# A change to a kernel

A Trainium2 kernel in Tile. Each change is traced through the code before it is run; then its result is given, and at the end why.

## The inputs

From the reference program:

~~~python
D_MODEL = 2048
BATCH = 1
SEQ = 512
DEPTH = 2
MIX = D_MODEL
D_MLA = MIX // 2
D_CONV = MIX - D_MLA
N_HEADS = 8
NOPE_DIM = 128
ROPE_DIM = 64
V_DIM = D_MLA // N_HEADS
QK_DIM = NOPE_DIM + ROPE_DIM
Q_LORA = 512
KV_LORA = 256
ROPE_THETA = 10000.0
Q_BLOCK = 128
CONV_K = 31
IN_COLS = Q_LORA + KV_LORA + ROPE_DIM + D_MLA + 2 * D_CONV + D_CONV
EPS = 1e-6
kernel_name = "hybrid_mla_conformer_conv_headgroups"
_drawn_inputs = setup_inputs
def setup_inputs(seed: int = 0) -> dict:
    key = jax.random.key(seed)
    ks = jax.random.split(key, 24)
    f32 = jnp.float32
    def w(k, shape, fan_in):
        return jax.random.normal(k, shape, f32) * (fan_in ** -0.5)
    def gain(k, shape):
        return 1.0 + 0.05 * jax.random.normal(k, shape, f32)
    def small(k, shape):
        return 0.02 * jax.random.normal(k, shape, f32)
    x = jax.random.normal(ks[0], (BATCH, SEQ, D_MODEL), f32)
    c = jax.random.normal(ks[1], (BATCH, D_MODEL), f32)
    offsets = jax.random.randint(ks[2], (BATCH, 1), 0, 1024, dtype=jnp.int32)
    positions = offsets + jnp.arange(SEQ, dtype=jnp.int32)[None, :]
    return {
        'x': x,
        'c': c,
        'positions': positions,
        'ada_w': w(ks[3], (DEPTH, D_MODEL, 3 * D_MODEL), D_MODEL),
        'ada_b': small(ks[4], (DEPTH, 3 * D_MODEL)),
        'norm_g': gain(ks[5], (DEPTH, D_MODEL)),
        'w_in': w(ks[6], (DEPTH, D_MODEL, IN_COLS), D_MODEL),
        'q_lat_g': gain(ks[7], (DEPTH, Q_LORA)),
        'w_q_up': w(ks[8], (DEPTH, Q_LORA, N_HEADS * QK_DIM), Q_LORA),
        'kv_lat_g': gain(ks[9], (DEPTH, KV_LORA)),
        'w_kv_up': w(ks[10], (DEPTH, KV_LORA, N_HEADS * (NOPE_DIM + V_DIM)), KV_LORA),
        'q_norm_g': gain(ks[11], (DEPTH, QK_DIM)),
        'k_norm_g': gain(ks[12], (DEPTH, QK_DIM)),
        'glu_b': small(ks[13], (DEPTH, 2 * D_CONV)),
        'dw_w': w(ks[14], (DEPTH, CONV_K, D_CONV), CONV_K),
        'dw_b': small(ks[15], (DEPTH, D_CONV)),
        'conv_ln_g': gain(ks[16], (DEPTH, D_CONV)),
        'conv_ln_b': small(ks[17], (DEPTH, D_CONV)),
        'w_pw': w(ks[18], (DEPTH, D_CONV, D_CONV), D_CONV),
        'b_pw': small(ks[19], (DEPTH, D_CONV)),
        'w_out': w(ks[20], (DEPTH, MIX, D_MODEL), MIX),
    }
def setup_inputs(seed=0):
    import zlib
    import numpy as np
    out = dict(_drawn_inputs(seed))
    spreads = {}
    factors = {'ada_b': 3.003,
     'q_lat_g': 8.0,
     'kv_lat_g': 4.418,
     'q_norm_g': 8.0,
     'k_norm_g': 8.0,
     'glu_b': 8.0,
     'dw_b': 6.359,
     'conv_ln_g': 3.281,
     'conv_ln_b': 8.0,
     'b_pw': 6.014}
    for name, (base, spread) in spreads.items():
        noise = np.random.default_rng([zlib.crc32(name.encode()), seed]).standard_normal(out[name].shape)
        drawn = base * np.exp(spread * noise) if base else spread * noise
        out[name] = __import__('jax').numpy.asarray(drawn.astype(out[name].dtype))
    for name, factor in factors.items():
        out[name] = (out[name] * factor).astype(out[name].dtype)
    return out
~~~

## The kernel

This version passes the check below.

~~~python
import math
from contextlib import ExitStack
import concourse.bass as bass
import concourse.tile as tile
from concourse import mybir
from concourse.masks import make_identity
from concourse._compat import with_exitstack
F32 = mybir.dt.float32
F32R = mybir.dt.float32r
I32 = mybir.dt.int32
AF = mybir.ActivationFunctionType
ALU = mybir.AluOpType
AX = mybir.AxisListType
P = 128
S = 512
D = 2048
KC = D // P
NT = S // P
DEPTH = 2
H = 8
DC = 1024
NCC = DC // P
CK = 31
EPS = 1e-6
QKD = 192
SCALE = 1.0 / math.sqrt(QKD)
MASKV = -(2.0 ** 100)
TWO_PI = 2.0 * math.pi
C1 = 6.28125
C2 = float.fromhex("0x1.fb4p-10")
C3 = TWO_PI - C1 - C2
MAGIC = 12582912.0
VOFF = {}
_o = 0
NA = 64
for _n, _w in (("ada_b", 48), ("norm_g", 16), ("qlg", 4), ("kvlg", 2), ("qng", 1), ("kng", 1), ("krg", 1),
               ("krs", 1), ("qrg", 1), ("qrs", 1),
               ("glu_v", 8), ("glu_g", 8), ("dw_b", 8), ("lng", 8), ("lnb", 8), ("bpw", 8), ("dw", 8 * CK)):
    VOFF[_n] = _o
    _o += _w
NV = _o
@with_exitstack
def hybrid_trunk(ctx, tc, xT, c, pos, invf, vec, adaT, w_s, w_t, w_kr, w_q, w_kv, w_pw, w_o, outT):
    nc = tc.nc
    V, A, T = nc.vector, nc.scalar, nc.tensor
    cp = ctx.enter_context(tc.tile_pool(name="cp", bufs=1))
    lp = ctx.enter_context(tc.tile_pool(name="lp", bufs=2))
    wp = ctx.enter_context(tc.tile_pool(name="wp", bufs=2))
    big = ctx.enter_context(tc.tile_pool(name="big", bufs=22))
    mid = ctx.enter_context(tc.tile_pool(name="mid", bufs=1))
    pp = ctx.enter_context(tc.tile_pool(name="pp", bufs=2, space=bass.MemoryType.PSUM))
    dp = ctx.enter_context(tc.tile_pool(name="dp", bufs=1, space=bass.MemoryType.DRAM))
    x1d = dp.tile([KC, P, S], F32, tag="x1d", name="x1d")
    cd = dp.tile([NCC // 2, P, 2, S], F32, tag="cd", name="cd")
    uid = [0]
    def nm(s):
        uid[0] += 1
        return f"{s}_{uid[0]}"
    def r4(n):
        return big.tile([P, 2, S], F32R, tag="r4", name=nm(n))
    def r4f(n):
        return big.tile([P, 2, S], F32, tag="r4", name=nm(n))
    def f2(n, tag="t", bufs=2, pool=None):
        if tag == "t":
            return tmp[0].tile([P, S], F32, tag=tag, bufs=tmp[1], name=nm(n))
        return (pool or mid).tile([P, S], F32, tag=tag, bufs=bufs, name=nm(n))
    tmp = [None, 0]
    def use_tmp(pool, bufs):
        tmp[0], tmp[1] = pool, bufs
    NM, NU = 13, 3
    WENG = SENG = nc.gpsimd
    AENG = V
    F0 = (1.5, .75, 1, 1.5, 1)
    F1 = (2, 1, 1, 2, 1)
    VBUD = 5.0
    NB = {'mm': 1, 'up': 2, 's': 2, 'pz': 2, 'cv': 1}
    def psum(tag, n):
        return pp.tile([P, S], F32, tag=tag, bufs=NB[tag], name=nm(n))
    WT = ['mm', 'up', 'up']
    wtn = [0]
    def wpsum(n):
        wtn[0] += 1
        return psum(WT[wtn[0] % len(WT)], n)
    def f(ap):
        return ap.bitcast(F32)
    def ms(n):
        return f2(n, "m", NM)
    phase = ExitStack()
    sp = phase.enter_context(tc.tile_pool(name="sp", bufs=1))
    use_tmp(sp, 3)
    ident = cp.tile([P, P], F32, tag="ident", name="ident")
    make_identity(nc, ident)
    ones = cp.tile([P, P], F32, tag="ones", name="ones")
    V.memset(ones, 1.0)
    identr = cp.tile([P, P], F32R, tag="identr", name="identr")
    A.copy(out=identr, in_=ident)
    maskf = f2("maskf")[:, 0:P]
    V.memset(maskf, 0.0)
    nc.gpsimd.affine_select(out=maskf, in_=maskf, compare_op=ALU.is_ge, fill=MASKV, base=0,
                            pattern=[[-1, P]], channel_multiplier=1)
    maskr = cp.tile([P, P], F32R, tag="maskr", name="maskr")
    A.copy(out=maskr, in_=maskf)
    halves = cp.tile([P, 2], F32, tag="halves", name="halves")
    V.memset(halves, 0.0)
    V.memset(halves[0:64, 0:1], 1.0)
    V.memset(halves[64:128, 1:2], 1.0)
    cosT = cp.tile([P, S], F32, tag="cosT", name="cosT")
    sinT = cp.tile([P, S], F32, tag="sinT", name="sinT")
    def rope_tables():
        posi = sp.tile([P, S], I32, tag="t", bufs=3, name="posi")
        nc.sync.dma_start(out=posi, in_=pos.partition_broadcast(P))
        iv = cp.tile([P, 1], F32, tag="iv", name="iv")
        nc.sync.dma_start(out=iv, in_=invf)
        ang, rd = f2("ang"), f2("rd")
        V.tensor_copy(out=ang, in_=posi)
        V.tensor_scalar(out=ang, in0=ang, scalar1=iv, scalar2=None, op0=ALU.mult)
        V.tensor_scalar(out=rd, in0=ang, scalar1=1.0 / TWO_PI, scalar2=MAGIC, op0=ALU.mult, op1=ALU.add)
        V.tensor_scalar(out=rd, in0=rd, scalar1=MAGIC, scalar2=None, op0=ALU.subtract)
        for cc in (C1, C2, C3):
            V.scalar_tensor_tensor(out=ang, in0=rd, scalar=-cc, in1=ang, op0=ALU.mult, op1=ALU.add)
        V.tensor_scalar(out=ang, in0=ang, scalar1=3.1415925, scalar2=-3.1415925, op0=ALU.min, op1=ALU.max)
        A.activation(out=sinT, in_=ang, func=AF.Sin)
        for p0 in (0, 64):
            V.tensor_scalar(out=sinT[p0:p0 + 32], in0=sinT[p0:p0 + 32], scalar1=-1.0, scalar2=None, op0=ALU.mult)
        V.tensor_scalar(out=rd, in0=ang, scalar1=-1.0, scalar2=None, op0=ALU.mult)
        V.tensor_max(out=rd, in0=rd, in1=ang)
        V.tensor_scalar(out=rd, in0=rd, scalar1=-1.0, scalar2=math.pi / 2, op0=ALU.mult, op1=ALU.add)
        A.activation(out=cosT, in_=rd, func=AF.Sin)
    def rsqrt_small(x, y, t):
        V.tensor_scalar(out=y.bitcast(I32), in0=x.bitcast(I32), scalar1=-0.5, scalar2=1597463007.0,
                        op0=ALU.mult, op1=ALU.add)
        cc = 1.0
        for it in range(3):
            if it == 0:
                V.tensor_mul(out=t, in0=y, in1=x)
            else:
                V.scalar_tensor_tensor(out=t, in0=y, scalar=cc, in1=x, op0=ALU.mult, op1=ALU.mult)
            V.tensor_mul(out=t, in0=t, in1=y)
            V.scalar_tensor_tensor(out=y, in0=t, scalar=-3.0, in1=y, op0=ALU.add, op1=ALU.mult)
            cc *= 0.25
        V.tensor_scalar(out=y, in0=y, scalar1=-0.125, scalar2=None, op0=ALU.mult)
    def token_sums(sq, rhs=None):
        ps = psum("pz", "st")
        rhs = ones[0:sq.shape[0], 0:1] if rhs is None else rhs
        w = rhs.shape[1]
        for i in range(NT):
            T.matmul(out=ps[:, i * w:(i + 1) * w], lhsT=sq[:, i * P:(i + 1) * P], rhs=rhs, start=True, stop=True)
        return ps[:, 0:NT] if w == 1 else ps[:, 0:NT * w].rearrange("p (i w) -> p i w", w=w)
    def token_bc(v):
        dg = f2("dg")
        dgv = dg.rearrange("p (i d) -> p i d", i=NT)
        V.tensor_mul(out=dgv, in0=ident.unsqueeze(1).to_broadcast([P, NT, P]),
                     in1=v.unsqueeze(2).to_broadcast([P, NT, P]))
        pb = psum("pz", "stb")
        for i in range(NT):
            T.matmul(out=pb[:, i * P:(i + 1) * P], lhsT=ones, rhs=dgv[:, i], start=True, stop=True)
        return pb
    def token_rsqrt_bc(sqsum, n, out):
        sm = lp.tile([P, 3, NT], F32, tag="sm", name=nm("sm"))
        V.tensor_scalar(out=sm[:, 0], in0=token_sums(sqsum), scalar1=1.0 / n, scalar2=EPS, op0=ALU.mult, op1=ALU.add)
        rsqrt_small(sm[:, 0], sm[:, 1], sm[:, 2])
        A.copy(out=out, in_=token_bc(sm[:, 1]))
    def load_w(src, a, b):
        raw = wp.tile([P, 1024], F32, tag="raw", bufs=3, name=nm("raw"))
        rawv = raw[:, :a * b].rearrange("p (a b) -> p a b", a=a)
        nc.sync.dma_start(out=rawv, in_=src)
        return rawv
    def split_w(rawv, eng):
        a, b = rawv.shape[1:]
        hi = wp.tile([P, 512], F32R, tag="hi", bufs=4, name=nm("hi"))
        lo = wp.tile([P, 512], F32R, tag="lo", bufs=4, name=nm("lo"))
        hiv = hi[:, :a * b].rearrange("p (a b) -> p a b", a=a)
        lov = lo[:, :a * b].rearrange("p (a b) -> p a b", a=a)
        A.copy(out=hiv, in_=rawv)
        i = eng.tensor_tensor(out=lov, in0=rawv, in1=f(hiv), op=ALU.subtract)
        if eng is nc.gpsimd:
            tc.keep_in_program_order(i)
        return hiv, lov
    def mm3(ps, whi, wlo, mhi, mlo, start, stop):
        T.matmul(out=ps, lhsT=whi, rhs=mhi, start=start, stop=False)
        T.matmul(out=ps, lhsT=whi, rhs=mlo, start=False, stop=False)
        T.matmul(out=ps, lhsT=wlo, rhs=mhi, start=False, stop=stop)
    def wtile(ps, src, mov, starts, eng):
        for k0 in starts:
            raw = load_w(src[:, k0:k0 + 8, :], 8, P)
            for q in (0, 4):
                hi, lo = split_w(raw[:, q:q + 4], eng)
                for k in range(4):
                    m = mov[k0 + q + k]
                    mm3(ps, hi[:, k], lo[:, k], m[:, 0], m[:, 1], k0 == starts[0] and q + k == 0,
                        k0 == starts[-1] and q + k == 7)
            yield
    bgq = []
    def bg(budget):
        while bgq and budget > 0:
            cost, fn = bgq.pop(0)
            fn()
            budget -= cost
    avec, lvec, mods = [], [None], []
    for l in range(DEPTH):
        t = lp.tile([P, NA], F32, tag="avec", name=nm("avec"))
        nc.sync.dma_start(out=t, in_=vec[l, :, 0:NA])
        avec.append(t)
        mods.append(lp.tile([P, 48], F32, tag="mod", name=nm("mod")))
    def vv(l, n, j=0, w=1):
        o = VOFF[n] + j
        return avec[l][:, o:o + w] if o < NA else lvec[0][:, o - NA:o - NA + w]
    class Gemv:
        def __init__(self, pool, bufs):
            self.pool, self.bufs = pool, bufs
            self.cb = pool.tile([P, D], F32, tag="cb", bufs=1, name=nm("cb"))
            nc.sync.dma_start(out=self.cb, in_=c.partition_broadcast(P))
            A.activation(out=self.cb, in_=self.cb, func=AF.Silu)
        def block(self, l, b):
            t = self.pool.tile([P, D], F32, tag="ada", bufs=self.bufs, name=nm("ada"))
            nc.sync.dma_start(out=t, in_=adaT[l, b])
            V.tensor_tensor_reduce(out=t, in0=t, in1=self.cb, scale=1.0, scalar=vv(l, "ada_b", b),
                                   op0=ALU.mult, op1=ALU.add, accum_out=mods[l][:, b:b + 1])
    def shift(l, j):
        return mods[l][:, j:j + 1]
    def gs(l, j):
        return mods[l][:, 16 + j:17 + j]
    def gate(l, j):
        return mods[l][:, 32 + j:33 + j]
    def make_gs(l, j, w=1):
        sl = mods[l][:, 16 + j:16 + j + w]
        V.scalar_tensor_tensor(out=sl, in0=sl, scalar=1.0, in1=vv(l, "norm_g", j, w), op0=ALU.add, op1=ALU.mult)
    def make_h(l, j, x, rstd):
        h = r4("h")
        V.tensor_mul(out=x, in0=x, in1=rstd)
        A.activation(out=x, in_=x, func=AF.Identity, bias=shift(l, j), scale=gs(l, j))
        A.copy(out=h[:, 0], in_=x)
        V.tensor_sub(out=h[:, 1], in0=x, in1=f(h[:, 0]))
        return h
    def square_sum(acc, x, j):
        if j == 0:
            A.activation(out=acc, in_=x, func=AF.Square)
        else:
            sq = f2("sq")
            A.activation(out=sq, in_=x, func=AF.Square)
            V.tensor_add(out=acc, in0=acc, in1=sq)
    def first_x():
        xs = []
        acc = ms("acc")
        for j in range(0, KC, 2):
            t = r4f("x")
            nc.sync.dma_start(out=t, in_=xT[j:j + 2].rearrange("k p t -> p k t"))
            for e in range(2):
                square_sum(acc, t[:, e], j + e)
                xs.append(t[:, e])
        return xs, acc
    def layer(l, xs, acc):
        last = l == DEPTH - 1
        lvec[0] = lp.tile([P, NV - NA], F32, tag="lvec", bufs=1, name=nm("lvec"))
        nc.sync.dma_start(out=lvec[0], in_=vec[l, :, NA:NV])
        vt = lambda n, j=0, w=1: vv(l, n, j, w)
        rstd = ms("rstd")
        token_rsqrt_bc(acc, D, rstd)
        tags = [t for t in ("up", "mm", "s", "pz", "cv") for _ in range(NB[t])]
        def chunk(tiles, src, hj, start, stop):
            raw = load_w(src, 8, P)
            for q in (0, 4):
                hi, lo = split_w(raw[:, q:q + 4], SENG)
                for n in range(4):
                    mm3(tiles[q + n], hi[:, n], lo[:, n], hj[:, 0], hj[:, 1], start, stop)
        def w_first(j):
            return w_s[l, j].rearrange("p (a b) -> p a b", a=8)
        h, part = [], [None] * H
        if l == 0:
            g = Gemv(sp, 3)
            def modulated(j):
                g.block(0, 16 + j)
                make_gs(0, j)
                g.block(0, j)
                h.append(make_h(0, j, xs[j], rstd))
            mg = [psum(t, "z") for t in tags]
            for j in range(8):
                modulated(j)
                chunk(mg, w_t[l, 0:H, :, j, :].rearrange("a p b -> p a b"), h[j], j == 0, j == 7)
            for n in range(H):
                part[n] = ms("part")
                (A.copy if n % 2 else V.tensor_copy)(out=part[n], in_=mg[n])
            first = [psum(t, "z") for t in tags]
            for j in range(8):
                modulated(j + 8)
                chunk(first, w_first(j), h[j], j == 0, False)
            for j in range(8, KC):
                chunk(first, w_first(j), h[j], False, j == KC - 1)
        else:
            first = [psum(t, "z") for t in tags]
            for j in range(KC):
                h.append(make_h(l, j, xs[j], rstd))
                chunk(first, w_first(j), h[j], j == 0, j == KC - 1)
        phase.close()
        ap = phase.enter_context(tc.tile_pool(name=f"ap{l}", bufs=1))
        use_tmp(ap, 2)
        sstat = lp.tile([P, 3, 2, NT], F32, tag="sstat", name=nm("sstat"))
        lat = []
        sacc = [f2("qss", "pr", 2, ap), f2("kvss", "pr", 2, ap)]
        for n in range(6):
            z = first[n]
            gcol = vt("qlg", n) if n < 4 else vt("kvlg", n - 4)
            t = r4("lat")
            A.activation(out=t[:, 0], in_=z, func=AF.Copy, scale=gcol)
            V.scalar_tensor_tensor(out=t[:, 1], in0=z, scalar=gcol, in1=f(t[:, 0]), op0=ALU.mult, op1=ALU.subtract)
            square_sum(sacc[n // 4], z, n % 4)
            lat.append(t)
        lat_q, lat_kv = lat[:4], lat[4:]
        mout = [None] * H
        u_tiles = [None] * NCC
        glub = lp.tile([P, 8], F32, tag="glub", name=nm("glub"))
        V.tensor_scalar(out=glub, in0=vt("glu_g", 0, 8), scalar1=0.5, scalar2=None, op0=ALU.mult)
        def mg_tile(j):
            z = psum("mm", "mg")
            yield from wtile(z, w_t[l, j], h, (0, 8) if part[j] is None else (8,), WENG)
            if part[j] is not None:
                V.tensor_add(out=part[j], in0=z, in1=part[j])
                z = part[j]
            m = part[j] if part[j] is not None else ms("mg")
            th = f2("mth")
            A.activation(out=th, in_=z, func=AF.Tanh, scale=0.5)
            V.scalar_tensor_tensor(out=m, in0=th, scalar=1.0, in1=z, op0=ALU.add, op1=ALU.mult)
            mout[j] = m
        def glu_gate(j, zg):
            u = mid.tile([P, S + CK - 1], F32, tag="u", bufs=NU, name=nm("u"))
            V.memset(u[:, 0:CK - 1], 0.0)
            A.activation(out=u[:, CK - 1:], in_=zg, func=AF.Tanh, scale=0.5, bias=glub[:, j:j + 1])
            V.tensor_scalar(out=u[:, CK - 1:], in0=u[:, CK - 1:], scalar1=0.5, scalar2=0.5, op0=ALU.mult, op1=ALU.add)
            u_tiles[j] = u
        def glu_val(j, zv):
            u = u_tiles[j]
            V.scalar_tensor_tensor(out=u[:, CK - 1:], in0=zv, scalar=vt("glu_v", j), in1=u[:, CK - 1:],
                                   op0=ALU.add, op1=ALU.mult)
        csum = ms("csum")
        def conv_ops(j):
            u = u_tiles[j]
            box = []
            def tap(k):
                w = vt("dw", j * CK + k)
                if k == 0:
                    box.append(psum("cv", "cv"))
                    V.tensor_scalar(out=box[0], in0=u[:, 0:S], scalar1=w, scalar2=vt("dw_b", j),
                                    op0=ALU.mult, op1=ALU.add)
                else:
                    if k == CK - 1:
                        box.append(mid.tile([P, S], F32, tag="co", bufs=1, name=nm("co")))
                    V.scalar_tensor_tensor(out=box[-1], in0=u[:, k:k + S], scalar=w, in1=box[0],
                                           op0=ALU.mult, op1=ALU.add)
            def end():
                o = box[1]
                nc.sync.dma_start(out=cd[j // 2, :, j % 2], in_=o)
                if j == 0:
                    A.copy(out=csum, in_=o)
                else:
                    V.tensor_add(out=csum, in0=csum, in1=o)
            bgq.extend((0.6, lambda k=k: tap(k)) for k in range(CK))
            bgq.append((0.6, end))
        def conv_tile(j):
            for fn, is_gate in ((glu_gate, 1), (glu_val, 0)):
                z = psum("mm", "z")
                yield from wtile(z, w_t[l, 8 + 2 * (j - 1) + is_gate], h, (0, 8), WENG)
                fn(j, z)
            conv_ops(j)
        glu_gate(0, first[7])
        glu_val(0, first[6])
        conv_ops(0)
        def filler():
            for j in range(H):
                yield from mg_tile(j)
                if 2 <= j:
                    yield from conv_tile(j - 1)
            yield from conv_tile(7)
        filling = filler()
        due = [0]
        def fill(n):
            due[0] += n
            while due[0] >= 1:
                due[0] -= 1
                if next(filling, 0) is None:
                    bg(VBUD)
        FA, FB, FC, FD, FE = F0 if l == 0 else F1
        kz = psum("mm", "kz")
        for k0 in (0, 8):
            raw = load_w(w_kr[l, :, k0:k0 + 8, :], 8, 64)
            for q in (0, 4):
                cb = wp.tile([P, 4, P], F32R, tag="hi", bufs=4, name=nm("krw"))
                A.copy(out=cb[:, :, 0:64], in_=raw[:, q:q + 4])
                V.tensor_sub(out=cb[:, :, 64:128], in0=raw[:, q:q + 4], in1=f(cb[:, :, 0:64]))
                for k in range(4):
                    kk = k0 + q + k
                    if kk:
                        T.matmul(out=kz[0:64], lhsT=cb[:, k, 0:64], rhs=h[kk][:, 1], start=False, stop=False)
                    T.matmul(out=kz, lhsT=cb[:, k, :], rhs=h[kk][:, 0], start=kk == 0, stop=kk == KC - 1)
                    if kk == 0:
                        T.matmul(out=kz[0:64], lhsT=cb[:, k, 0:64], rhs=h[kk][:, 1], start=False, stop=False)
        fill(FA)
        rlat = lp.tile([P, 2, NT], F32, tag="rlat", name=nm("rlat"))
        rlat2 = lp.tile([P, 2, NT], F32, tag="rlat2", name=nm("rlat2"))
        for q, n in ((0, 512), (1, 256)):
            V.tensor_scalar(out=sstat[:, 0, q], in0=token_sums(sacc[q]), scalar1=1.0 / n, scalar2=EPS,
                            op0=ALU.mult, op1=ALU.add)
        rsqrt_small(sstat[:, 0], rlat, sstat[:, 2])
        V.tensor_mul(out=rlat2, in0=rlat, in1=rlat)
        V.tensor_mul(out=sstat[:, 1, 1], in0=sstat[:, 0, 1], in1=rlat[:, 1])
        def rotate(x, n, g, gs, out):
            sw = f2("sw")
            for p0 in range(0, n, 64):
                A.copy(out=sw[p0:p0 + 32], in_=x[p0 + 32:p0 + 64])
                A.copy(out=sw[p0 + 32:p0 + 64], in_=x[p0:p0 + 32])
            V.scalar_tensor_tensor(out=out[0:n], in0=x[0:n], scalar=g[0:n], in1=cosT[0:n], op0=ALU.mult, op1=ALU.mult)
            V.scalar_tensor_tensor(out=sw[0:n], in0=sw[0:n], scalar=gs[0:n], in1=sinT[0:n], op0=ALU.mult, op1=ALU.mult)
            V.tensor_add(out=out[0:n], in0=out[0:n], in1=sw[0:n])
        krs = lp.tile([P, NT], F32, tag="krs", name=nm("krs"))
        RK = ap.tile([P, 2, S], F32R, tag="RK", name=nm("RK"))
        k1, k2 = f2("k1"), f2("k2")
        A.copy(out=k2[0:64], in_=kz[64:128])
        V.tensor_add(out=k1[0:64], in0=kz[0:64], in1=k2[0:64])
        ksq = f2("ksq")
        A.activation(out=ksq[0:64], in_=k1[0:64], func=AF.Square)
        V.tensor_copy(out=krs, in_=token_sums(ksq[0:64]))
        kr = f2("kr", "kfb", 2, ap)
        rotate(k1, 64, vt("krg"), vt("krs"), kr)
        V.tensor_mul(out=kr[0:64], in0=token_bc(sstat[:, 1, 1])[0:64], in1=kr[0:64])
        for p0 in (0, 64):
            A.copy(out=RK[p0:p0 + 64, 0], in_=kr[0:64])
            V.tensor_sub(out=RK[p0:p0 + 64, 1], in0=kr[0:64], in1=f(RK[0:64, 0]))
        def split_evac(z, g, tag, n):
            t = ap.tile([P, 2, S], F32R, tag=tag, bufs=2, name=nm(n))
            A.activation(out=t[:, 0], in_=z, func=AF.Copy, scale=g)
            V.scalar_tensor_tensor(out=t[:, 1], in0=z, scalar=g, in1=f(t[:, 0]), op0=ALU.mult, op1=ALU.subtract)
            return t
        def up_pair(p):
            pst = lp.tile([P, 5, NT, 4], F32, tag="pst", name=nm("pst"))
            qst, kst, ms_, y, t = (pst[:, q] for q in range(5))
            def square_stat(z, dst, rows=slice(0, P)):
                sq = f2("sq")
                A.activation(out=sq[rows], in_=z[rows], func=AF.Square)
                return sq
            raw = load_w(w_kv[l, p], 8, P)
            hi, lo = split_w(raw[:, 0:4], AENG)
            KT = []
            for e in range(2):
                z = psum("up", "kz")
                for k in range(2):
                    n = 2 * e + k
                    mm3(z, hi[:, n], lo[:, n], lat_kv[k][:, 0], lat_kv[k][:, 1], k == 0, k == 1)
                KT.append(split_evac(z, vt("kng"), "KT", "KT"))
                sq = f2("sq")
                A.activation(out=sq, in_=z, func=AF.Square)
                V.tensor_copy(out=kst[:, :, e], in_=token_sums(sq))
            fill(FB)
            raw_n = load_w(w_q[l, p, :, 0:8], 8, P)
            raw_r = load_w(w_q[l, p, :, 8:12], 4, P)
            QT = []
            for e in range(3):
                hi, lo = split_w(raw_n[:, 4 * e:4 * e + 4] if e < 2 else raw_r, AENG)
                z = psum("up", "qz")
                for k in range(4):
                    mm3(z, hi[:, k], lo[:, k], lat_q[k][:, 0], lat_q[k][:, 1], k == 0, k == 3)
                sq = f2("sq")
                A.activation(out=sq, in_=z, func=AF.Square)
                if e < 2:
                    QT.append(split_evac(z, vt("qng"), "QT", "QT"))
                    V.tensor_copy(out=qst[:, :, e], in_=token_sums(sq))
                else:
                    V.tensor_copy(out=qst[:, :, 2:4], in_=token_sums(sq, halves))
                    qr = f2("qr")
                    rotate(z, P, vt("qrg"), vt("qrs"), qr)
                    R = []
                    for e2 in range(2):
                        r = ap.tile([P, S], F32R, tag="R", bufs=2, name=nm("R"))
                        a, b = (slice(64 * e2, 64 * e2 + 64), slice(64 - 64 * e2, 128 - 64 * e2))
                        A.copy(out=r[a], in_=qr[a])
                        V.tensor_sub(out=r[b], in0=qr[a], in1=f(r[a]))
                        R.append(r)
                fill(FB)
            raw = load_w(w_kv[l, p, :, 4:8], 4, P)
            hi, lo = split_w(raw, AENG)
            vt4 = [mid.tile([P, 2, 256], F32R, tag="m", bufs=NM, name=nm("v")) for _ in range(4)]
            vhv = [vt4[i // 2][:, i % 2] for i in range(NT)]
            vlv = [vt4[2 + i // 2][:, i % 2] for i in range(NT)]
            for i in range(NT):
                tk = slice(i * P, (i + 1) * P)
                z = psum("up", "vz")[:, 0:256]
                for k in range(2):
                    wh, wl = (a[:, 2 * k:2 * k + 2].rearrange("p e d -> p (e d)") for a in (hi, lo))
                    T.matmul(out=z, lhsT=lat_kv[k][:, 0, tk], rhs=wh, start=k == 0, stop=False)
                    T.matmul(out=z, lhsT=lat_kv[k][:, 1, tk], rhs=wh, start=False, stop=False)
                    T.matmul(out=z, lhsT=lat_kv[k][:, 0, tk], rhs=wl, start=False, stop=k == 1)
                A.activation(out=vhv[i], in_=z, func=AF.Copy, scale=rlat[:, 1, i:i + 1])
                V.scalar_tensor_tensor(out=vlv[i], in0=z, scalar=rlat[:, 1, i:i + 1], in1=f(vhv[i]),
                                       op0=ALU.mult, op1=ALU.subtract)
            b2 = lambda a: a.unsqueeze(2).to_broadcast([P, NT, 2])
            V.tensor_add(out=ms_[:, :, 0:2], in0=qst[:, :, 0:2], in1=qst[:, :, 2:4])
            V.tensor_mul(out=ms_[:, :, 0:2], in0=ms_[:, :, 0:2], in1=b2(rlat2[:, 0]))
            V.tensor_mul(out=ms_[:, :, 2:4], in0=kst[:, :, 0:2], in1=b2(rlat2[:, 1]))
            V.tensor_add(out=ms_[:, :, 2:4], in0=ms_[:, :, 2:4], in1=b2(krs))
            V.tensor_scalar(out=ms_, in0=ms_, scalar1=1.0 / QKD, scalar2=EPS, op0=ALU.mult, op1=ALU.add)
            rsqrt_small(ms_, y, t)
            V.scalar_tensor_tensor(out=t[:, :, 0:2], in0=y[:, :, 0:2], scalar=SCALE, in1=b2(rlat[:, 0]),
                                   op0=ALU.mult, op1=ALU.mult)
            V.tensor_mul(out=t[:, :, 2:4], in0=y[:, :, 2:4], in1=b2(rlat[:, 1]))
            return KT, QT, R, vhv, vlv, t
        def key_factor(sc, e):
            kf = f2("kf", "kfb", 2, ap)
            A.copy(out=kf, in_=token_bc(sc[:, :, 2 + e]))
            return kf
        def attend(e, KT, QT, R, kf, sc):
            pt = ap.tile([P, 2, 2, 5 * P], F32R, tag="pt", name=nm("pt"))
            sm = lp.tile([P, 4, NT], F32, tag="smx", name=nm("smx"))
            rh = slice(64 * e, 64 * e + 64)
            for i in range(NT):
                n = (i + 1) * P
                tk = slice(i * P, n)
                z = psum("s", "sc")
                T.matmul(out=z[:, :n], lhsT=QT[:, 0, tk], rhs=KT[:, 0, :n], start=True, stop=False)
                T.matmul(out=z[:, :n], lhsT=QT[:, 1, tk], rhs=KT[:, 0, :n], start=False, stop=False)
                T.matmul(out=z[:, :n], lhsT=QT[:, 0, tk], rhs=KT[:, 1, :n], start=False, stop=False)
                T.matmul(out=z[:, tk], lhsT=identr, rhs=maskr, start=False, stop=False)
                T.matmul(out=z[:, :n], lhsT=R[:, tk], rhs=RK[:, 0, :n], start=False, stop=False)
                T.matmul(out=z[:, :n], lhsT=R[rh, tk], rhs=RK[rh, 1, :n], start=False, stop=True)
                mx, nb, sums, rec = (sm[:, q, i:i + 1] for q in range(4))
                scl = sc[:, i, e:e + 1]
                pr = f2("pr", "pr", 2, ap)
                V.tensor_tensor_reduce(out=pr[:, :n], in0=z[:, :n], in1=kf[:, :n], scale=1.0, scalar=-3.4e38,
                                       op0=ALU.mult, op1=ALU.max, accum_out=mx)
                V.tensor_scalar(out=nb, in0=mx, scalar1=scl, scalar2=-1.0, op0=ALU.mult, op1=ALU.mult)
                A.activation(out=pr[:, :n], in_=pr[:, :n], func=AF.Exp, scale=scl, bias=nb, accum_out=sums)
                V.reciprocal(out=rec, in_=sums)
                V.tensor_scalar(out=pr[:, :n], in0=pr[:, :n], scalar1=rec, scalar2=None, op0=ALU.mult)
                z2 = psum("pz", "pz")
                order = {0: [0], 1: [0, 1], 2: [0, 1, 2], 3: [0, 1, 3, 2]}[i]
                for s_, b in enumerate(order):
                    T.transpose(out=z2[:, s_ * P:(s_ + 1) * P], in_=pr[:, b * P:(b + 1) * P], identity=ident)
                z2v = z2.rearrange("p (b q) -> p b q", b=NT)
                def evac(s0, ns, dsts):
                    A.copy(out=dsts(0), in_=z2v[:, s0:s0 + ns])
                    V.tensor_sub(out=dsts(1), in0=z2v[:, s0:s0 + ns], in1=f(dsts(0)))
                if i == 0:
                    evac(0, 1, lambda q: pt[:, q, 0:1, 0:P])
                else:
                    flat = lambda q: pt[:, q].rearrange("p r c -> p (r c)")
                    o0, o1 = i * P, 640 + (i - 1) * P
                    evac(0, 2, lambda q: pair_ap(flat(q), o0, o1 - o0))
                    if i == 2:
                        evac(2, 1, lambda q: pt[:, q, 1:2, 3 * P:4 * P])
                    if i == 3:
                        evac(2, 2, lambda q: pair_ap(flat(q), 4 * P, 640))
            return pt
        def values(hd, pt, vhv, vlv):
            e = hd % 2
            z = psum("up", "pv")
            for b in range(NT):
                mov = {0: (0, 0), 1: (1, 0), 2: (1, 3 * P), 3: (0, 4 * P)}[b]
                nq = (NT - b) * P
                o = z[:, b * P:S]
                ph = pt[:, 0, mov[0], mov[1]:mov[1] + nq]
                pl = pt[:, 1, mov[0], mov[1]:mov[1] + nq]
                es = slice(e * P, (e + 1) * P)
                T.matmul(out=o, lhsT=vhv[b][:, es], rhs=ph, start=b == 0, stop=False)
                T.matmul(out=o, lhsT=vhv[b][:, es], rhs=pl, start=False, stop=False)
                T.matmul(out=o, lhsT=vlv[b][:, es], rhs=ph, start=False, stop=b == NT - 1)
            m = mout[hd]
            V.scalar_tensor_tensor(out=m, in0=z, scalar=0.5, in1=m, op0=ALU.mult, op1=ALU.mult)
        def pair_ap(flat, off, step):
            a = flat[:, off:off + P]
            return bass.AP(a.tensor, a.offset, [list(a.ap[0]), [step, 2], [1, P]])
        for p in range(H // 2):
            KT, QT, R, vhv, vlv, sc = up_pair(p)
            fill(FC)
            for e in range(2):
                kf = key_factor(sc, e)
                pt = attend(e, KT[e], QT[e], R[e], kf, sc)
                fill(FD)
                values(2 * p + e, pt, vhv, vlv)
                fill(FE)
        fill(100)
        todo = [(l, 32 + j) for j in range(KC)]
        if not last:
            todo += [(l + 1, b) for b in range(32)]
        phase.close()
        bp = phase.enter_context(tc.tile_pool(name=f"bp{l}", bufs=1))
        use_tmp(bp, 2)
        mean, vacc, crs = ms("mean"), ms("vacc"), ms("crs")
        ctile = []
        def ln_mean():
            V.tensor_scalar(out=csum, in0=csum, scalar1=1.0 / DC, scalar2=None, op0=ALU.mult)
            pm = psum("pz", "pm")
            T.matmul(out=pm, lhsT=ones, rhs=csum, start=True, stop=True)
            A.copy(out=mean, in_=pm)
        def ln_center(j):
            if j % 2 == 0:
                t = bp.tile([P, 2, S], F32, tag="c", bufs=4, name=nm("c"))
                nc.sync.dma_start(out=t, in_=cd[j // 2])
                ctile.extend((t[:, 0], t[:, 1]))
            V.tensor_sub(out=ctile[j], in0=ctile[j], in1=mean)
            square_sum(vacc, ctile[j], j)
        def ln_silu(j):
            V.tensor_mul(out=ctile[j], in0=ctile[j], in1=crs)
            A.activation(out=ctile[j], in_=ctile[j], func=AF.Silu, scale=vt("lng", j), bias=vt("lnb", j))
        bgq.append((2.0, ln_mean))
        for j in range(NCC):
            bgq.append((1.2, lambda j=j: ln_center(j)))
        bgq.append((3.0, lambda: token_rsqrt_bc(vacc, DC, crs)))
        for j in range(NCC):
            bgq.append((0.8, lambda j=j: ln_silu(j)))
        g = Gemv(bp, 1)
        GC = 1
        cg = []
        for j in range(NCC):
            for _ in range(GC):
                g.block(*todo.pop(0))
            z = wpsum("cg")
            for _ in wtile(z, w_t[l, 22 + j], h, (0, 8), WENG):
                bg(VBUD)
            if j % 2 == 0:
                t = r4f("cg")
            A.activation(out=t[:, j % 2], in_=z, func=AF.Silu)
            cg.append(t[:, j % 2])
        bg(1e9)
        u2 = []
        for j in range(NCC):
            t = r4("u2")
            A.copy(out=t[:, 0], in_=ctile[j])
            V.tensor_sub(out=t[:, 1], in0=ctile[j], in1=f(t[:, 0]))
            u2.append(t)
        def cat_split(src):
            t = r4("cat")
            A.copy(out=t[:, 0], in_=src)
            V.tensor_sub(out=t[:, 1], in0=src, in1=f(t[:, 0]))
            return t
        ccat = []
        for j in range(NCC):
            for _ in range(2):
                if todo:
                    g.block(*todo.pop(0))
            z = wpsum("pw")
            for _ in wtile(z, w_pw[l, j], u2, (0,), V):
                pass
            y = f2("y")
            V.scalar_tensor_tensor(out=y, in0=z, scalar=vt("bpw", j), in1=cg[j], op0=ALU.add, op1=ALU.mult)
            ccat.append(cat_split(y))
        cat = [cat_split(mout[j]) for j in range(H)] + ccat
        nxs = []
        nacc = None if last else ms("nacc")
        for j in range(KC):
            for _ in range(2):
                if todo:
                    g.block(*todo.pop(0))
            z = wpsum("wo")
            for _ in wtile(z, w_o[l, j], cat, (8, 0), V):
                pass
            xr = f2("xr", "xr", 2, bp)
            nc.sync.dma_start(out=xr, in_=xT[j] if l == 0 else x1d[j])
            if last:
                t = xr
            elif j < 12:
                if j % 2 == 0:
                    tp = r4f("x1")
                t = tp[:, j % 2]
            else:
                t = ms("x1")
            V.scalar_tensor_tensor(out=t, in0=z, scalar=gate(l, j), in1=xr, op0=ALU.mult, op1=ALU.add)
            nc.sync.dma_start(out=outT[j] if last else x1d[j], in_=t)
            if not last:
                nxs.append(t)
                square_sum(nacc, t, j)
        if not last:
            make_gs(l + 1, 0, 16)
        return nxs, nacc
    xs, acc = first_x()
    rope_tables()
    for l in range(DEPTH):
        xs, acc = layer(l, xs, acc)
    phase.close()
_INS = ["xT", "c", "pos", "invf", "vec", "adaT", "w_s", "w_t", "w_kr", "w_q", "w_kv", "w_pw", "w_o"]
def layout(x, c, positions, ada_w, ada_b, norm_g, w_in, q_lat_g, w_q_up, kv_lat_g, w_kv_up, q_norm_g, k_norm_g,
           glu_b, dw_w, dw_b, conv_ln_g, conv_ln_b, w_pw, b_pw, w_out):
    import numpy as np
    L = DEPTH
    a = {}
    a["xT"] = x[0].T.reshape(KC, P, S)
    a["c"] = c[0]
    a["pos"] = positions[0]
    invf = (1.0 / (np.float32(10000.0) ** (np.arange(0, 64, 2, dtype=np.float32) / np.float32(64)))).astype(np.float32)
    a["invf"] = np.tile(invf, 4).reshape(P, 1)
    col = lambda v: v.reshape(L, -1, P).transpose(0, 2, 1)
    kr, qr = k_norm_g[:, P:], q_norm_g[:, P:]
    dup = lambda v: np.concatenate([v, v], axis=1)
    swap = lambda v: np.concatenate([v[:, 32:], v[:, :32]], axis=1)
    a["vec"] = np.concatenate([
        col(ada_b), col(norm_g), col(q_lat_g), col(kv_lat_g), col(q_norm_g[:, :P]), col(k_norm_g[:, :P]), col(dup(kr)),
        col(dup(swap(kr))), col(dup(qr)), col(dup(swap(qr))),
        col(glu_b[:, :DC]), col(glu_b[:, DC:]), col(dw_b), col(conv_ln_g), col(conv_ln_b), col(b_pw),
        dw_w.reshape(L, CK, NCC, P).transpose(0, 3, 2, 1).reshape(L, P, NCC * CK)], axis=2)
    a["adaT"] = ada_w.transpose(0, 2, 1).reshape(L, 48, P, D)
    q, kv, kr, mg, val, gt, cgt = np.split(w_in, [512, 768, 832, 1856, 2880, 3904], axis=2)
    rows = lambda w: w.reshape(L, -1, P, w.shape[2])
    a["w_s"] = np.concatenate([rows(q), rows(kv), rows(val)[..., :P], rows(gt)[..., :P]], axis=3)
    tiles = lambda w: w.reshape(L, -1, P, w.shape[2] // P, P).transpose(0, 3, 2, 1, 4)
    vg = np.stack([tiles(val), tiles(gt)], axis=2).reshape(L, 16, P, KC, P)
    a["w_t"] = np.concatenate([tiles(mg), vg[:, 2:], tiles(cgt)], axis=1)
    a["w_kr"] = rows(kr).transpose(0, 2, 1, 3)
    w = w_q_up.reshape(L, 4, P, 4, 2, QKD).transpose(0, 3, 2, 4, 1, 5)
    rope = w[..., P:].transpose(0, 1, 2, 4, 3, 5).reshape(L, 4, P, 1, 4, P)
    a["w_q"] = np.concatenate([w[..., :P], rope], axis=3).reshape(L, 4, P, 12, P)
    w = w_kv_up.reshape(L, 2, P, 4, 2, 2, P)
    kv_k, kv_v = w[..., 0, :].transpose(0, 3, 2, 4, 1, 5), w[..., 1, :].transpose(0, 3, 2, 1, 4, 5)
    a["w_kv"] = np.concatenate([kv_k, kv_v], axis=3).reshape(L, 4, P, 8, P)
    a["w_pw"] = tiles(w_pw)
    a["w_o"] = tiles(w_out)
    return {n: np.ascontiguousarray(a[n]) for n in _INS}
def kernel(**inputs):
    import numpy as np
    import concourse.bacc as bacc
    from concourse.bass_utils import run_bass_kernel_spmd
    nc = bacc.Bacc("TRN2", target_bir_lowering=False, num_devices=1)
    lay = layout(**{k: np.asarray(v) for k, v in inputs.items()})
    arrays, args = {}, []
    for n in _INS:
        arrays[f"in_{n}_dram"] = lay[n]
        args.append(nc.dram_tensor(f"in_{n}_dram", lay[n].shape, mybir.dt.from_np(lay[n].dtype), kind="ExternalInput").ap())
    out = nc.dram_tensor("out_0_dram", (KC, P, S), F32, kind="ExternalOutput").ap()
    with tile.TileContext(nc) as tc:
        hybrid_trunk(tc, *args, out)
    r = run_bass_kernel_spmd(nc, [arrays], core_ids=[0])
    got = r.results[0]["out_0_dram"]
    return np.ascontiguousarray(got.reshape(D, S).T).reshape(1, S, D)
~~~

## The check

Each version is built for the chip and then run in the instruction-level simulator with its race detector on. The run must end, and the outputs must be finite and agree with the reference within bounds. A version can fail by a data race, a semaphore race, a deadlock, NaN or inf, wrong values, a read of memory that it has not written, or a refusal by the build. The simulator fills memory that was never written with NaN and refuses most reads of bytes that still belong to an earlier tile. Tile gives a tile its slot at its first write; tiles of one tag take their slots in the order in which the code first writes them, while other ready work may be reordered; a deadlock over slots is found when the kernel is built. The race detector takes semaphore waits and drains, with what follows from them, as order. Queue order serves between TensorE's matmuls and transposes, except in the row-tile case below; on another engine it does not order a compute instruction's write after an earlier compute instruction's read, whatever the distance. It also counts as data races, when nothing orders them, two engines on one PSUM bank and 32-partition quadrant, reads included; two matmuls from different row tiles of one tiling mode into one bank and quadrant; and two Pool instructions in which different Q7 cores both read or both write the same 16 partitions, the cores being counted from each operand's start partition. A wait on an engine's compute instruction covers its earlier compute instructions. Most reads of SBUF or PSUM bytes last written under another tensor's name are refused, padding included.

## Change 1, to the kernel above

~~~diff
--- before.py
+++ after.py
@@ -51,6 +51,7 @@
     pp = ctx.enter_context(tc.tile_pool(name="pp", bufs=2, space=bass.MemoryType.PSUM))
     dp = ctx.enter_context(tc.tile_pool(name="dp", bufs=1, space=bass.MemoryType.DRAM))
     x1d = dp.tile([KC, P, S], F32, tag="x1d", name="x1d")
+    kfd = dp.tile([DEPTH * 4, 2 * NT, P], F32, tag="kfd", name="kfd")
     cd = dp.tile([NCC // 2, P, 2, S], F32, tag="cd", name="cd")
     uid = [0]
     def nm(s):
@@ -70,9 +71,12 @@
     NM, NU = 13, 3
     WENG = SENG = nc.gpsimd
     AENG = V
-    F0 = (1.5, .75, 1, 1.5, 1)
-    F1 = (2, 1, 1, 2, 1)
-    VBUD = 5.0
+    F0 = (3, 1.5, 2, 3, 2)
+    F1 = (4, 2, 2, 4, 2)
+    FOLD = nc.gpsimd
+    MR, GS, GB, GC = 0.67, 12, 2, (1, 1, 1.6)
+    KFB = 1
+    VBUD = 2.5
     NB = {'mm': 1, 'up': 2, 's': 2, 'pz': 2, 'cv': 1}
     def psum(tag, n):
         return pp.tile([P, S], F32, tag=tag, bufs=NB[tag], name=nm(n))
@@ -189,7 +193,7 @@
                     m = mov[k0 + q + k]
                     mm3(ps, hi[:, k], lo[:, k], m[:, 0], m[:, 1], k0 == starts[0] and q + k == 0,
                         k0 == starts[-1] and q + k == 7)
-            yield
+                yield
     bgq = []
     def bg(budget):
         while bgq and budget > 0:
@@ -281,16 +285,25 @@
                 part[n] = ms("part")
                 (A.copy if n % 2 else V.tensor_copy)(out=part[n], in_=mg[n])
             first = [psum(t, "z") for t in tags]
-            for j in range(8):
-                modulated(j + 8)
-                chunk(first, w_first(j), h[j], j == 0, False)
-            for j in range(8, KC):
-                chunk(first, w_first(j), h[j], False, j == KC - 1)
+            m = 8.0
+            for j in range(KC):
+                m = min(m + MR, KC)
+                while len(h) < int(m):
+                    modulated(len(h))
+                if m == KC:
+                    for _ in range(2):
+                        if todo and len(todo) > 64 - GS:
+                            g.block(*todo.pop(0))
+                chunk(first, w_first(j), h[j], j == 0, j == KC - 1)
         else:
             first = [psum(t, "z") for t in tags]
             for j in range(KC):
                 h.append(make_h(l, j, xs[j], rstd))
+                if j >= 2 and todo:
+                    gemv[0].block(*todo.pop(0))
                 chunk(first, w_first(j), h[j], j == 0, j == KC - 1)
+        while last and todo:
+            gemv[0].block(*todo.pop(0))
         phase.close()
         ap = phase.enter_context(tc.tile_pool(name=f"ap{l}", bufs=1))
         use_tmp(ap, 2)
@@ -418,7 +431,7 @@
         ksq = f2("ksq")
         A.activation(out=ksq[0:64], in_=k1[0:64], func=AF.Square)
         V.tensor_copy(out=krs, in_=token_sums(ksq[0:64]))
-        kr = f2("kr", "kfb", 2, ap)
+        kr = f2("kr", "pr", 2, ap)
         rotate(k1, 64, vt("krg"), vt("krs"), kr)
         V.tensor_mul(out=kr[0:64], in0=token_bc(sstat[:, 1, 1])[0:64], in1=kr[0:64])
         for p0 in (0, 64):
@@ -430,12 +443,20 @@
             V.scalar_tensor_tensor(out=t[:, 1], in0=z, scalar=g, in1=f(t[:, 0]), op0=ALU.mult, op1=ALU.subtract)
             return t
         def up_pair(p):
-            pst = lp.tile([P, 5, NT, 4], F32, tag="pst", name=nm("pst"))
-            qst, kst, ms_, y, t = (pst[:, q] for q in range(5))
-            def square_stat(z, dst, rows=slice(0, P)):
-                sq = f2("sq")
-                A.activation(out=sq[rows], in_=z[rows], func=AF.Square)
-                return sq
+            pst = lp.tile([P, 3, NT, 4], F32, tag="pst", name=nm("pst"))
+            ms_, y, t = (pst[:, q] for q in range(3))
+            fold = {}
+            def square(z, key, e):
+                if key not in fold:
+                    fold[key] = [ap.tile([P, S], F32, tag="fold", bufs=3, name=nm("fold")) for _ in range(2)]
+                t, t2 = fold[key]
+                if e == 2:
+                    A.activation(out=t2, in_=z, func=AF.Square)
+                else:
+                    for o, i in ((t, e), (t2, 1 - e)):
+                        A.activation(out=o[64 * e:64 * e + 64], in_=z[64 * i:64 * i + 64], func=AF.Square)
+                if e:
+                    FOLD.tensor_add(out=t, in0=t, in1=t2)
             raw = load_w(w_kv[l, p], 8, P)
             hi, lo = split_w(raw[:, 0:4], AENG)
             KT = []
@@ -445,9 +466,7 @@
                     n = 2 * e + k
                     mm3(z, hi[:, n], lo[:, n], lat_kv[k][:, 0], lat_kv[k][:, 1], k == 0, k == 1)
                 KT.append(split_evac(z, vt("kng"), "KT", "KT"))
-                sq = f2("sq")
-                A.activation(out=sq, in_=z, func=AF.Square)
-                V.tensor_copy(out=kst[:, :, e], in_=token_sums(sq))
+                square(z, "k", e)
             fill(FB)
             raw_n = load_w(w_q[l, p, :, 0:8], 8, P)
             raw_r = load_w(w_q[l, p, :, 8:12], 4, P)
@@ -457,13 +476,10 @@
                 z = psum("up", "qz")
                 for k in range(4):
                     mm3(z, hi[:, k], lo[:, k], lat_q[k][:, 0], lat_q[k][:, 1], k == 0, k == 3)
-                sq = f2("sq")
-                A.activation(out=sq, in_=z, func=AF.Square)
+                square(z, "q", e)
                 if e < 2:
                     QT.append(split_evac(z, vt("qng"), "QT", "QT"))
-                    V.tensor_copy(out=qst[:, :, e], in_=token_sums(sq))
                 else:
-                    V.tensor_copy(out=qst[:, :, 2:4], in_=token_sums(sq, halves))
                     qr = f2("qr")
                     rotate(z, P, vt("qrg"), vt("qrs"), qr)
                     R = []
@@ -491,20 +507,24 @@
                 V.scalar_tensor_tensor(out=vlv[i], in0=z, scalar=rlat[:, 1, i:i + 1], in1=f(vhv[i]),
                                        op0=ALU.mult, op1=ALU.subtract)
             b2 = lambda a: a.unsqueeze(2).to_broadcast([P, NT, 2])
-            V.tensor_add(out=ms_[:, :, 0:2], in0=qst[:, :, 0:2], in1=qst[:, :, 2:4])
-            V.tensor_mul(out=ms_[:, :, 0:2], in0=ms_[:, :, 0:2], in1=b2(rlat2[:, 0]))
-            V.tensor_mul(out=ms_[:, :, 2:4], in0=kst[:, :, 0:2], in1=b2(rlat2[:, 1]))
+            V.tensor_mul(out=ms_[:, :, 0:2], in0=token_sums(fold["q"][0], halves), in1=b2(rlat2[:, 0]))
+            V.tensor_mul(out=ms_[:, :, 2:4], in0=token_sums(fold["k"][0], halves), in1=b2(rlat2[:, 1]))
             V.tensor_add(out=ms_[:, :, 2:4], in0=ms_[:, :, 2:4], in1=b2(krs))
             V.tensor_scalar(out=ms_, in0=ms_, scalar1=1.0 / QKD, scalar2=EPS, op0=ALU.mult, op1=ALU.add)
             rsqrt_small(ms_, y, t)
             V.scalar_tensor_tensor(out=t[:, :, 0:2], in0=y[:, :, 0:2], scalar=SCALE, in1=b2(rlat[:, 0]),
                                    op0=ALU.mult, op1=ALU.mult)
-            V.tensor_mul(out=t[:, :, 2:4], in0=y[:, :, 2:4], in1=b2(rlat[:, 1]))
-            return KT, QT, R, vhv, vlv, t
-        def key_factor(sc, e):
-            kf = f2("kf", "kfb", 2, ap)
-            A.copy(out=kf, in_=token_bc(sc[:, :, 2 + e]))
-            return kf
+            kft = lp.tile([P, 2, NT], F32, tag="kft", name=nm("kft"))
+            V.tensor_mul(out=kft, in0=y[:, :, 2:4].rearrange("p i e -> p e i"),
+                         in1=rlat[:, 1].unsqueeze(1).to_broadcast([P, 2, NT]))
+            kp = psum("pz", "kp")
+            T.transpose(out=kp[0:2 * NT, 0:P], in_=kft.rearrange("p e i -> p (e i)"), identity=ident)
+            kfs = lp.tile([2 * NT, P], F32, tag="kfs", name=nm("kfs"))
+            V.tensor_copy(out=kfs, in_=kp[0:2 * NT, 0:P])
+            nc.sync.dma_start(out=kfd[l * 4 + p], in_=kfs)
+            kf = ap.tile([P, 2, S], F32, tag="kf", bufs=KFB, name=nm("kf"))
+            nc.sync.dma_start(out=kf, in_=kfd[l * 4 + p].rearrange("(e i) t -> e (i t)", e=2).partition_broadcast(P))
+            return KT, QT, R, vhv, vlv, t, kf
         def attend(e, KT, QT, R, kf, sc):
             pt = ap.tile([P, 2, 2, 5 * P], F32R, tag="pt", name=nm("pt"))
             sm = lp.tile([P, 4, NT], F32, tag="smx", name=nm("smx"))
@@ -566,18 +586,14 @@
             a = flat[:, off:off + P]
             return bass.AP(a.tensor, a.offset, [list(a.ap[0]), [step, 2], [1, P]])
         for p in range(H // 2):
-            KT, QT, R, vhv, vlv, sc = up_pair(p)
+            KT, QT, R, vhv, vlv, sc, kf = up_pair(p)
             fill(FC)
             for e in range(2):
-                kf = key_factor(sc, e)
-                pt = attend(e, KT[e], QT[e], R[e], kf, sc)
+                pt = attend(e, KT[e], QT[e], R[e], kf[:, e], sc)
                 fill(FD)
                 values(2 * p + e, pt, vhv, vlv)
                 fill(FE)
         fill(100)
-        todo = [(l, 32 + j) for j in range(KC)]
-        if not last:
-            todo += [(l + 1, b) for b in range(32)]
         phase.close()
         bp = phase.enter_context(tc.tile_pool(name=f"bp{l}", bufs=1))
         use_tmp(bp, 2)
@@ -604,12 +620,16 @@
         bgq.append((3.0, lambda: token_rsqrt_bc(vacc, DC, crs)))
         for j in range(NCC):
             bgq.append((0.8, lambda j=j: ln_silu(j)))
-        g = Gemv(bp, 1)
-        GC = 1
+        if not last:
+            gemv.append(Gemv(bp, GB))
+        def more(n):
+            owed[0] += 0 if last else n
+            while owed[0] >= 1 and len(todo) > KC:
+                gemv[0].block(*todo.pop(0))
+                owed[0] -= 1
         cg = []
         for j in range(NCC):
-            for _ in range(GC):
-                g.block(*todo.pop(0))
+            more(GC[0])
             z = wpsum("cg")
             for _ in wtile(z, w_t[l, 22 + j], h, (0, 8), WENG):
                 bg(VBUD)
@@ -631,9 +651,7 @@
             return t
         ccat = []
         for j in range(NCC):
-            for _ in range(2):
-                if todo:
-                    g.block(*todo.pop(0))
+            more(GC[1])
             z = wpsum("pw")
             for _ in wtile(z, w_pw[l, j], u2, (0,), V):
                 pass
@@ -644,9 +662,7 @@
         nxs = []
         nacc = None if last else ms("nacc")
         for j in range(KC):
-            for _ in range(2):
-                if todo:
-                    g.block(*todo.pop(0))
+            more(GC[2])
             z = wpsum("wo")
             for _ in wtile(z, w_o[l, j], cat, (8, 0), V):
                 pass
@@ -668,6 +684,8 @@
         if not last:
             make_gs(l + 1, 0, 16)
         return nxs, nacc
+    todo = [(0, 32 + j) for j in range(KC)] + [(1, j) for j in range(48)]
+    gemv, owed = [], [0]
     xs, acc = first_x()
     rope_tables()
     for l in range(DEPTH):
~~~

### Trace

1. Hunks in order.
- New DRAM tile `kfd`, shape [8, 8, 128].
- `F0`, `F1` doubled, `VBUD` halved; new `FOLD = nc.gpsimd`, `MR, GS, GB, GC`, `KFB = 1`.
- `wtile` yields after each group of 4 k-steps instead of 8.
- Layer-0 `first` loop: paced `modulated`, extra `g.block` from a global `todo`. Layer 1: `gemv[0].block` inside and after the `first` loop.
- `kr` moves from tag "kfb" to tag "pr".
- `pst` shrinks to 3 planes; new `square` with tag "fold" (bufs 3) in `ap`, ScalarE writes, GpSimd add.
- Statistics from `token_sums(fold[..][0], halves)`; new `kft`, `kp` (PSUM "pz"), `kfs`, a round trip through `kfd` into `kf` [128, 2, 512].
- `attend` takes `kf[:, e]`; the per-layer `todo` goes.
- `gemv.append(Gemv(bp, GB))` for layer 0 only; `more` paces blocks in three loops.
- Global `todo` (64 entries), `gemv`, `owed`.

2. Is `h[j]` built before `chunk` reads it? `m` runs 8.67, 9.34, 10.01, …, 15.37 at j=10 and is clamped to 16 at j=11. At j=0 `len(h)` is 8, at j=10 it is 15, from j=11 it is 16. The length always exceeds j.

3. Extra blocks in layer 0. With `m == KC` for j=11..15, two pops each give 10 pops; the length goes 64 to 54 and stays above `64 - GS` = 52. Blocks (0,32)..(0,41) run on `g`, whose pool `sp` is still open.

4. Do the `mods` columns get written before their reads?
- cg loop, `GC[0]` = 1: 8 pops, (0,42..47), (1,0), (1,1); length 46. All layer-0 gates exist before the wo loop.
- pw loop: 8 pops, (1,2..9); length 38.
- wo loop, 1.6 per trip: 22 pops are available before `len(todo) > KC` fails. Cumulative credit is 22.4 at j=13, so (1,10..31) are done before `make_gs(l + 1, 0, 16)`.
- Layer 1: j=2..15 pop 14, `while last and todo` pops the last 2: (1,32..47), read only by `gate` in the last wo loop.
- `bp0` is closed by the first `phase.close()` of layer 1, which follows that `while`. `gemv[0].cb` is therefore read under its own name in an open pool.
- `more` in layer 1 adds 0 and `len(todo)` is 0, so it does nothing.

5. Fill pacing. Yields double along with the credits. The filler has 8 × 2 + 7 × 8 = 72 yields in layer 0 and 8 × 4 + 56 = 88 in layer 1. Credits are FA + 4 × (4 FB + FC + 2 FD + 2 FE) = 3 + 4 × 18 = 75 and 4 + 4 × 22 = 92, and `fill(100)` follows.
Is `mout[hd]` set before `values(hd)`? In layer 1 the credits before `values` are 18, 24, 40, 46, 62, 68, 84, 90. The `next` call that finishes `mg_tile(j)` is number 5, 9, 13, 25, 37, 49, 61, 73. Layer 0 has credits 14, 19, 32, 37, 50, 55, 68, 73 against 3, 5, 7, 17, 27, 37, 47, 57. Every head is ready.
A yield now falls between q=0 and q=4 with `raw` still needed. Inside `up_pair` the first suspension points hold at most the filler's `raw` plus `raw_n` and `raw_r`: 3 of 3 slots. A filler load during `fill(FB)` at e=0 comes after its own previous `raw` was split at q=4, so that slot frees. `bg` runs only once the filler is exhausted or in the cg loop: 8 × 4 × 2.5 = 80 cost, as before, then `bg(1e9)`.

6. `kr` on tag "pr" (2 slots). `qss` and `kvss` hold both slots; their last readers are `token_sums(sacc[q])`, traced before `rotate(k1, ..., kr)` first writes `kr`. `kr` is last read by the `RK` writes, before any `pr` of `attend`. No cycle forms.

7. Values of `square`. For e=0: `t[0:64]` = head-0 rows 0:64 squared, `t2[0:64]` = head-0 rows 64:128 squared. For e=1: `t[64:128]` = head-1 rows 64:128, `t2[64:128]` = head-1 rows 0:64. Then `t += t2`, with all 128 partitions of both written. For e=2 `t2` takes the rope squares, head 0 in rows 0:64 and head 1 in 64:128, matching the old `halves` use, and is added again. Summing with `halves` gives nope plus rope per head. The ScalarE shift between partitions 64 and 0 from PSUM reads whole 64-partition ranges through dim 0 of each operand.

8. "fold" slots, 3 for 4 tiles per pair. Write order: k.t, k.t2, q.t, q.t2. The fourth needs k.t2's slot, released by the GpSimd add at k's e=1, traced earlier. k.t and q.t live until `token_sums` at the end of `up_pair`, which precedes the next pair's writes. No slot deadlock.

9. GpSimd operands. `FOLD.tensor_add` has three SBUF fp32 operands, each on partitions 0..127, so each Q7 core touches the same 16 partitions in it and in the neighbouring `split_w` subtractions. The Trainium skill, GPSIMD Engine Reference, restricts the cross-core hazard to partitions written by a different core, and forbids PSUM operands; neither occurs. The add at e=2 follows ScalarE's rewrite of `t2`, which follows the add at e=1; these are tile dependencies that Tile turns into waits.

10. PSUM. `token_sums(..., halves)` writes 4 single matmuls of 2 columns into one "pz" bank, each `start=True, stop=True`; nothing accumulates. `V.tensor_mul` takes one PSUM input. The transpose of `kft` [128, 8] writes `kp[0:8, 0:128]` in fp32; `kfs` copies exactly that range.

11. The `kfd` round trip. `kft[p, e, i]` makes row `e*4+i` of `kfs` the factors of tokens i*128..i*128+127. `"(e i) t -> e (i t)"` gives [2, 512] in token order, broadcast on 128 partitions; only the source repeats. The Trainium skill, DMA: Bandwidth & Descriptors, warns that one queue does not order a read after a write. `kfd` is a `dp.tile`, so the load waits on the store through Tile's dependency, and index `l * 4 + p` is written once. `kf` with one slot is released by the last `attend` of pair p before pair p+1's load; the readers need no later sync-queue DMA.

12. Space. `ap` drops "kfb" (4 KiB) and gains "fold" (6 KiB) and "kf" (4 KiB): +6 KiB. `bp0` gains 8 KiB through `GB` = 2.
Persistent, in KiB: big 88, mid 26 + 6.25 + 2, wp 12 + 8 + 8, cp about 6.1, lp about 4.6 with `kfs` at 1: about 161.
`sp`: 6 + 8 + 24 = 38, total 199. `ap`: t 4, pr 4, RK 4, KT 8, QT 8, R 4, pt 10, fold 6, kf 4 = 52, total about 213. `bp0`: t 4, c 16, cb 8, ada 16, xr 4 = 48, total about 209.
The Trainium skill, SBUF — State Buffer, gives 224 KiB active and about 208 KiB after the descriptor scratch. The old `ap` was 46 KiB with about 160 persistent, roughly 206 to 207 KiB. In bytes the new peak is 90112 + 35136 + 28672 + about 6200 + about 4700 + 53248 = about 218070, against about 208 KiB with the scratch reserved and 229376 without. The kernel's DMAs all issue from `nc.sync`, but the printed lines do not show which limit the allocator applies.

13. Weighing. Indices, values, slots and ordering close in steps 2 to 11. The open item is space: the `ap` phase reaches about 213 KiB and `bp0` about 209 KiB, both above the roughly 208 KiB stated as usable, while the passing version sat just below it. No line releases the scratch. The forecast is a refusal at build for lack of SBUF, met before any simulation; a pass remains possible if the full 224 KiB is granted.

Verdict before the run: the build refuses it (chance of passing: 35 in 100).

### Result

The version was refused by the build.

~~~text
ValueError: Not enough space for pool "ap0" with 52 kb per partition, max_allocated=0 in MemoryType.SB. There was 47.1875 kb per partition left
  Pool allocated at kernel.py:308
  line 743, in kernel: hybrid_trunk(tc, *args, out)
~~~

## Trying a fix

Step 12 found it: the message's 52 kb for ap0 are its `ap` sum, against 47.1875 kb left, 4.8125 too few. Its `bp0` total of 48 would miss too. `fold` can share `pr`'s two idle slots once the key sums move forward; `xr` can share `c`.

~~~diff
--- before.py
+++ after.py
@@ -449,5 +449,5 @@
             def square(z, key, e):
                 if key not in fold:
-                    fold[key] = [ap.tile([P, S], F32, tag="fold", bufs=3, name=nm("fold")) for _ in range(2)]
+                    fold[key] = [f2("fold", "pr", 2, ap) for _ in range(2)]
                 t, t2 = fold[key]
                 if e == 2:
@@ -468,4 +468,6 @@
                 KT.append(split_evac(z, vt("kng"), "KT", "KT"))
                 square(z, "k", e)
+            V.tensor_mul(out=ms_[:, :, 2:4], in0=token_sums(fold["k"][0], halves),
+                         in1=rlat2[:, 1].unsqueeze(2).to_broadcast([P, NT, 2]))
             fill(FB)
             raw_n = load_w(w_q[l, p, :, 0:8], 8, P)
@@ -509,5 +511,4 @@
             b2 = lambda a: a.unsqueeze(2).to_broadcast([P, NT, 2])
             V.tensor_mul(out=ms_[:, :, 0:2], in0=token_sums(fold["q"][0], halves), in1=b2(rlat2[:, 0]))
-            V.tensor_mul(out=ms_[:, :, 2:4], in0=token_sums(fold["k"][0], halves), in1=b2(rlat2[:, 1]))
             V.tensor_add(out=ms_[:, :, 2:4], in0=ms_[:, :, 2:4], in1=b2(krs))
             V.tensor_scalar(out=ms_, in0=ms_, scalar1=1.0 / QKD, scalar2=EPS, op0=ALU.mult, op1=ALU.add)
@@ -667,5 +668,5 @@
             for _ in wtile(z, w_o[l, j], cat, (8, 0), V):
                 pass
-            xr = f2("xr", "xr", 2, bp)
+            xr = bp.tile([P, 2, S], F32, tag="c", bufs=4, name=nm("xr"))[:, 0]
             nc.sync.dma_start(out=xr, in_=xT[j] if l == 0 else x1d[j])
             if last:
~~~

`ap0` falls to 46 kb and `bp0` to 44, both under 47.1875. The key pair is summed before the query pair's first writes, and `attend` takes `pr` only after the query sums, so two slots suffice; `c` is free once `u2` is split. The risk left is a fault the refusal hid, above all in the `kfd` round trip or the finer filler, which steps 5 and 11 support. A pass is likelier than not. Chance of passing: 82 in 100.

The patched version deadlocked.

~~~text
DeadlockException: Deadlock detected!
Tile lvec_1263_6962 (needed by I-6963, InstDMACopy from kernel.py::259) is waiting for a slot of tag 'lvec' of pool 'lp' (bufs=1); all of that tag's slots are held by lvec_32_193.
Tile mg_264_1391 (needed by I-1398, InstMatmult from kernel.py::184) is waiting for a slot of tag 'mm' of pool 'pp' (bufs=1); all of that tag's slots are held by kz_257_1342.
Tile raw_313_1619 (needed by I-1620, InstDMACopy from kernel.py::170) is waiting for a slot of tag 'raw' of pool 'wp' (bufs=3); all of that tag's slots are held by raw_273_1442, raw_303_1586, raw_304_1588.
Tile hi_305_1590 (needed by I-1592, InstTensorCopy from kernel.py::178) is waiting for a slot of tag 'hi' of pool 'wp' (bufs=4); all of that tag's slots are held by hi_266_1394, hi_269_1416, hi_274_1444, hi_301_1565.
[cut]
~~~

### A second try, on top of the first

The first fault is gone: the pools fit, and a deadlock it hid shows. `mg_264` waits for the `mm` slot of `kz_257`. `kz` is freed only by the reads into `k2` and `k1`, on tag `t`, traced after `fill(FA)`. In layer 0 `FA` is now 3, and the third `next` finishes `mg_tile(0)`: it writes `mth`, also on `t`, from `mg_264`, then starts head 1, hence `raw_273` and `hi_274`. So `k2` follows `mth` in the tag's order, `mth` needs `mg_264`, which needs `kz` freed: a cycle. At 1.5 only one `next` ran and `mth` came later. The `hi`, `raw` and `lvec` waits likely follow from it; the message is cut. The repair here reads `kz` before the filler takes `mm`; moving `fill(FA)` keeps the pacing.

~~~diff
--- before.py
+++ after.py
@@ -407,5 +407,4 @@
                     if kk == 0:
                         T.matmul(out=kz[0:64], lhsT=cb[:, k, 0:64], rhs=h[kk][:, 1], start=False, stop=False)
-        fill(FA)
         rlat = lp.tile([P, 2, NT], F32, tag="rlat", name=nm("rlat"))
         rlat2 = lp.tile([P, 2, NT], F32, tag="rlat2", name=nm("rlat2"))
@@ -429,4 +428,5 @@
         A.copy(out=k2[0:64], in_=kz[64:128])
         V.tensor_add(out=k1[0:64], in0=kz[0:64], in1=k2[0:64])
+        fill(FA)
         ksq = f2("ksq")
         A.activation(out=ksq[0:64], in_=k1[0:64], func=AF.Square)
~~~

With `kz` read first, `mg_264` gets its `mm` slot. `k1` stays live across the fill, but `k2` is finished, so `mth` has the other of the two `t` slots, and `ksq` and `sw` follow it. The code around the later fills holds no `t` or `mm` tile of its own, and `raw` peaks at three. The sums of credits are unchanged. What remains is a slot cycle in the cut lines, or a race or wrong value never yet simulated. Chance of passing: 80 in 100.

The patched version passed the check.

The run confirms both cures for the check, the patched version not having been run on a chip. The moved `fill(FA)` is the one difference between the version that deadlocked and the one that passed. The printed lines show `mg_264` waiting for `kz_257`; that `k2` waits behind `mth` on tag "t" is read from the code. The whole change stays, `GB` = 2 included. Given up is some overlap: the next pair's squares wait for `attend`'s last "pr" tiles, and the first fillers come after the reads of `kz`.

## Why change 1 failed

A pool must fit in what the pools already open leave of each partition, about 208 KiB in all; step 12 cites the rule. Before the change `ap0` needed 46 KiB and fitted.

The second fault has its own rule: the reads that free a slot must not write a tile that stands, in its tag's order of first writes, behind a tile whose first write depends on the next tile of that slot. `FA` = 1.5 kept to it in layer 0.

On a chip. The build refuses this version, so no program exists and nothing reaches a chip.

The trace in hindsight. Step 12 decided the build fault; its doubt about the unprinted limit is settled: about 208 KiB applies.

False in step 12: "6.25" for `u` is 3 × 2168 = 6504 B, 6.35 KiB, which makes `mid` 35176 B before padding and not "35136"; `lp` "about 4700" recounts to about 4300 B. False in step 5: "`bg` runs only once the filler is exhausted or in the cg loop". A bare `yield` returns `None` and the exhausted filler returns 0, so `if next(filling, 0) is None` runs `bg(VBUD)` after every yield and not after exhaustion.

`bp0` at 48 KiB would have been refused too, by the limit that the message shows (not run alone). The patched version keeps `GB` = 2 and brings that pool to 44 KiB through `xr` on tag "c".

False in step 13: "Indices, values, slots and ordering close in steps 2 to 11". Step 5 counts when each head is ready for `values` and how many `raw` slots are held, but not that the third `next` lets `th` take its place in tag "t" before `k2`. The deadlock of the first try and the pass after `fill(FA)` moved bear this out.

To carry over. When a change adds tags or `bufs` to a phase pool, or tiles to a persistent pool, sum slots × bytes per partition for each phase plus the persistent pools. Compare the total with the roughly 208 KiB usable, not the 224 KiB active. When it raises a filler's credits, recount at each fill which tiles are still unread whose slots the filler takes, and whether their reads write to a tag in which the filler's tiles now come first.
